# A change to a kernel

A Trainium2 kernel in raw Bass. Each change is traced through the code before it is run; then its result is given, and at the end why.

## The inputs

From the reference program:

~~~python
D_MODEL = 1024
BATCH = 1
SEQ = 256
DEPTH = 1
NORM_EPS = 1e-6
D_FF = 2816
ATTN_HEAD_DIM = 64
ATTN_HEADS_PER_GROUP = 4
ATTN_GROUPS = ((128, 1), (512, 4), (2048, 16))
N_ATTN_GROUPS = 3
ATTN_WIDTH = N_ATTN_GROUPS * ATTN_HEADS_PER_GROUP * ATTN_HEAD_DIM
ATTN_OUT_WIDTH = ATTN_HEADS_PER_GROUP * ATTN_HEAD_DIM
ROPE_THETA = 500000.0
ROPE_DIM = ATTN_HEAD_DIM // 4
RWKV_HEAD_DIM = 64
RWKV_WIDTH = D_MODEL
RWKV_HEADS = RWKV_WIDTH // RWKV_HEAD_DIM
DECAY_LORA = 64
ICLR_LORA = 64
GATE_LORA = 160
RWKV_GN_EPS = 64e-5
RWKV_STREAM = 3 * RWKV_WIDTH + DECAY_LORA + ICLR_LORA + GATE_LORA
IN_COLS = 3 * ATTN_WIDTH + RWKV_STREAM + 2 * D_MODEL
DEPTH_2 = 2
N_A_LAYERS = DEPTH_2 // 2
N_B_LAYERS = DEPTH_2 - N_A_LAYERS
RET_HEADS = 4
RET_QK_DIM = D_MODEL // RET_HEADS
RET_V_DIM = 2 * RET_QK_DIM
RET_CHUNK = 128
RET_ROT_BASE = 10000.0
ATT_HEADS = 8
ATT_HEAD_DIM = D_MODEL // ATT_HEADS
ROPE_DIM_2 = ATT_HEAD_DIM // 4
MOBA_BLOCK = 256
MOBA_TOPK = 3
MOBA_Q_CHUNK = 32
def setup_inputs(seed=0):
    out = dict(first_inputs(seed))
    for name, value in second_inputs(seed + 1).items():
        if name != "x":
            out[name + "_2"] = value
    return out
def setup_inputs(seed=0):
    import zlib
    import numpy as np
    out = dict(_drawn_inputs(seed))
    spreads = {}
    factors = {'gate_bias': 2.723,
     'rwkv_w2': 8.0,
     'kv_norm_2': 8.0,
     'attn_norm_2': 8.0,
     'router_group_b_2': 6.315,
     'router_expert_b_2': 6.409}
    for name, (base, spread) in spreads.items():
        noise = np.random.default_rng([zlib.crc32(name.encode()), seed]).standard_normal(out[name].shape)
        drawn = base * np.exp(spread * noise) if base else spread * noise
        out[name] = jnp.asarray(drawn.astype(out[name].dtype))
    for name, factor in factors.items():
        out[name] = (out[name] * factor).astype(out[name].dtype)
    return out
~~~

## The kernel

This version passes the check below. Parts that the changes do not touch are left out, as marked.

~~~python
from contextlib import ExitStack
import math
import numpy as np
import concourse.bass as bass
from concourse import mybir
F32 = mybir.dt.float32
F32R = mybir.dt.float32r
I32 = mybir.dt.int32
ALU = mybir.AluOpType
ACT = mybir.ActivationFunctionType
AX = mybir.AxisListType
P = 128
# ... lines 13 to 15 left out
KT = D // P
CH = 2048
CC = CH // KT
TW = CH // 2
RING = 3
AHEAD = 4
# ... lines 22 to 30 left out
RW_HEADS, RW_N = 16, 64
# ... lines 32 to 44 left out
PHASES = [
    ("ffn1", 3 * FFN_GROUPS),
# ... lines 47 to 53 left out
    ("ffn2", 3 * FFN_GROUPS),
# ... lines 55 to 68 left out
STORED = {"moe0": START["moe0"], "moba": START["moe0"] + EXPERT_CHUNKS * EXPERTS}
STORED["moe1"] = STORED["moba"] + START["moe1"] - START["moba_k"]
# ... lines 71 to 90 left out
ACC = {n: i for i, n in enumerate(
    ["ffn1", "dil_v", "gate_a", "gate_r", "attn_up", "rwkv_out", "mix_out", "ffn2", "ret_v0", "ret_v1",
     "ret_g0", "ret_g1", "ret_out", "moe0", "moba_v", "moba_out", "moe1"])}
NORM = {n: i for i, n in enumerate(["ffn1", "mix", "ffn2", "ret", "moe0", "moba", "moe1", "final"])}
ARRIVING = {n: KT * i for i, n in enumerate(["ffn1", "mix", "ffn2", "ret", "moba"])}
TURN = {n: i for i, n in enumerate(["ffn1", "mix", "ffn2", "ret", "moe0", "moba", "moe1"])}
GROUP0 = {"ffn1": 0, "ffn2": FFN_GROUPS}
# ... lines 98 to 108 left out
def weight_stream(w):
# ... lines 110 to 141 left out
    ret = w["ret_w_in_2"][0]
    cols(ret[:, :2 * D])
    for c in range(2 * D, 6 * D, D):
        rows(ret[:, c:c + D])
# ... lines 146 to 195 left out
CONST = {"ident": (0, P), "head_ones": (P, P)}
KEPT = 2 * P
_at = KEPT
for _name, _n in [("dil_swap", P), ("dil_cos", T), ("dil_sin", T), ("dil_mask0", 3 * P), ("dil_mask1", 3 * T),
# ... lines 200 to 202 left out
    if _name is None:
# ... lines 204 to 211 left out
def const_table():
# ... lines 213 to 218 left out
    put("head_ones", (i[:, None] // 64 == i[None] // 64))
# ... lines 220 to 257 left out
            decay.append(np.where(diff >= 0, np.exp(gamma * np.maximum(diff, 0)), 0.0) * RET_DK ** -0.5)
    put("ret_decay", np.concatenate(decay, 1))
    moe = np.concatenate([i[:, None] < i[None], np.broadcast_to(i[None], (P, P)), np.ones((P, P))], 1)
    return np.concatenate([c, moe.astype(np.float32)], 1)
class Steps:
    def __init__(self, eng, sem):
        self.eng, self.sem, self.n = eng, sem, 0
    def did(self, ins):
        ins.then_inc(self.sem, 1)
        self.n += 1
    def settle(self):
        self.eng.wait_ge(self.sem, self.n)
def two_blocks(nc, stream, params, consts, x_in, gate_bias, gains, out):
    ctx = ExitStack()
    with ctx:
        def sb(name, *shape):
            return ctx.enter_context(nc.sbuf_tensor(name, [P, *shape], F32))
        def sem(name):
            return ctx.enter_context(nc.semaphore(name))
        def sbr(name, *shape):
            return ctx.enter_context(nc.sbuf_tensor(name, [P, *shape], F32R))
        ring = sb("ring", RING, CH)
        w_high, w_low = sbr("w_high", AHEAD, TW), sbr("w_low", AHEAD, TW)
        x_high, x_low = sbr("x_high", 2 * KT, T), sbr("x_low", 2 * KT, T)
        hid_high, hid_low = (t[:, HID_TILE:HID_TILE + 4, :].rearrange("p (q f) t -> p q f t", q=2)
                             for t in (x_high, x_low))
        overflow_group = ctx.enter_context(nc.sbuf_tensor("overflow_group", [P, 2], I32))
        par = sb("par", NPARAM)
        con = sb("con", TABLES)
        x = sb("x", NT, D)
        small = sb("small", 224)
        NA = 12
        arena = sb("arena", NA, CH)
        ps = ctx.enter_context(nc.psum_tensor("ps", [P, 8, 512], F32))
        wk = [ps[:, b, :] for b in range(4)]
        acc = [ps[:, 4 + b, :] for b in range(4)]
        accf = ps[:, 4:8, :].rearrange("p b n -> p (b n)")
        wkf = ps[:, 0:4, :].rearrange("p b n -> p (b n)")
        def A(i, n=1):
            return arena[:, i:i + n, :].rearrange("p a n -> p (a n)")
        def con_(name):
            at, n = CONST[name]
            at = at if at < FIRST_END else at - FIRST_END + KEPT
            return con[:, at:at + n]
        def par_(name, n=KT):
            return par[:, PARAM[name]:PARAM[name] + n]
        ident = con_("ident")
        def norm_banks(name):
            return acc if name == "moba" else wk
        xn = A(NA - 1).rearrange("p (t d) -> p t d", t=NT)
        junk = A(NA - 2).rearrange("p (t d) -> p t d", t=NT)
        ss, std, rstd, ss_ret = (small[:, n:n + 2] for n in (0, 2, 4, 6))
        sil = A(NA - 2)[:, 0:1024].rearrange("p (a f t) -> p a f t", a=2, f=2)
        hidT = A(NA - 2)[:, 1024:2048].rearrange("p (a f t) -> p a f t", a=2, f=2)
        def tiles(t, i, n=1):
            return t[:, i:i + n, :].rearrange("p k t -> p (k t)").bitcast(F32)
        def slot(n):
            return ring[:, n, :] if n < RING else arena[:, n - RING, :]
        landed = [sem(f"chunk_landed{s}") for s in range(RING + DEEP)]
        w_high_ready, w_low_ready, tiles_used = sem("w_high_ready"), sem("w_low_ready"), sem("tiles_used")
        x_high_ready, x_low_ready = sem("x_high_ready"), sem("x_low_ready")
        hidden_whole, hidden_high = sem("hidden_whole"), sem("hidden_high")
        first_tables, second_tables = sem("first_tables"), sem("second_tables")
        x_loaded = [sem(f"x_loaded{t}") for t in range(NT)]
        tables_loaded, gain_loaded, bias_loaded = (sem(n) for n in ("tables_loaded", "gain_loaded", "bias_loaded"))
        acc_done, acc_read = sem("acc_done"), sem("acc_read")
        mid_sum, mid_std, mid_scaled = sem("mid_sum"), sem("mid_std"), sem("mid_scaled")
        norm_sum, norm_std, norm_scaled, norm_turned = (sem(n) for n in (
            "norm_sum", "norm_std", "norm_scaled", "norm_turned"))
        silu_done, hidden_ready = sem("silu_done"), sem("hidden_ready")
        rope_raw, rope_swapped, rope_used, rope_done = (sem(n) for n in (
            "rope_raw", "rope_swapped", "rope_used", "rope_done"))
        scores_ready, scores_read, bias_ready, exp_done, probs_ready, probs_turned, probsT_ready, heads_ready, \
            heads_read = (sem(n) for n in (
                "scores_ready", "scores_read", "bias_ready", "exp_done", "probs_ready", "probs_turned",
                "probsT_ready", "heads_ready", "heads_read"))
        dve_steps, act_steps = sem("dve_steps"), sem("act_steps")
        zeroed = sem("zeroed")
        lora_low, z_high, z_low, merge_high, merge_low, ret_high, ret_low = (sem(n) for n in (
            "lora_low", "z_high", "z_low", "merge_high", "merge_low", "ret_high", "ret_low"))
        z_copied, z_shifted = sem("z_copied"), sem("z_shifted")
        lora_act, lora_done, lora_by_act, lora_by_dve, lora_keys = (sem(n) for n in (
            "lora_act", "lora_done", "lora_by_act", "lora_by_dve", "lora_keys"))
        kk_squared, kk_summed, kk_root, kk_inverse, kk_spread, kk_done = (sem(n) for n in (
            "kk_squared", "kk_summed", "kk_root", "kk_inverse", "kk_spread", "kk_done"))
        cum_done, decays_done, rk_done, rk_summed, bonus_done, keys_decayed, r_done, v_turned, v_tok, bk_turned, \
            bk_tok = (sem(n) for n in (
                "cum_done", "decays_done", "rk_done", "rk_summed", "bonus_done", "keys_decayed", "r_done", "v_turned",
                "v_tok", "bk_turned", "bk_tok"))
        lane_pe = [sem(f"lane_pe{i}") for i in range(4)]
        lane_dve = [sem(f"lane_dve{i}") for i in range(4)]
        lane_act = [sem(f"lane_act{i}") for i in range(4)]
        lane_pool = [sem(f"lane_pool{i}") for i in range(4)]
        y_centred, y_squared, y_var, y_std, y_normed, y_turned, y_affine, z_done = (sem(n) for n in (
            "y_centred", "y_squared", "y_var", "y_std", "y_normed", "y_turned", "y_affine", "z_done"))
        x_scaled, rot_read, rot_done, rs_ready, rs_masked, o_ready, o_summed, o_std, o_normed, ret_y_done, ret_turned \
            = (sem(n) for n in (
# ... lines 355 to 386 left out
        class Att:
            def __init__(self, base, heads, groups, dh, scale, mask, q, k, v, outT):
                self.units = [(h, i) for h in range(heads) for i in range(NT)]
                self.base, self.groups, self.dh, self.scale = base, groups, dh, scale
# ... lines 391 to 410 left out
        MOBA_FIRST = 8
        HALF = MOBA_HEADS // 2
        both = slice(0, 3 * P)
# ... lines 414 to 424 left out
        AR = A(8, 2).rearrange("p (a s t) -> p a s t", s=2, t=P)
# ... lines 426 to 436 left out
        state = A(0)[:, 0:PAIRS * RW_N].rearrange("p (k n) -> p k n", k=PAIRS)
# ... lines 438 to 451 left out
        head_ones = con_("head_ones")
# ... lines 453 to 463 left out
        outs_high, outs_low = (t[:, 4:8, :].rearrange("p k t -> p (k t)") for t in (x_high, x_low))
# ... lines 465 to 473 left out
        def toks_of(b):
            return x_low[:, b, :] if b in (2, 3) else x_high[:, 2 + b % 4, :]
        gain_row = A(0)[:, 0:D]
        @block.sync
        def _(sp):
# ... lines 479 to 492 left out
            def fetch(c, source):
                if LAST_IN[c] is not None:
                    sp.wait_ge(w_low_ready, 2 * LAST_IN[c] + 2)
                sp.dma_start(slot(SLOT[c]), source).then_inc(landed[SLOT[c]], 16)
            def experts(l):
                c0, s0 = START[f"moe{l}"], STORED[f"moe{l}"]
                for n, (u, part) in enumerate(ORDER):
# ... lines 500 to 515 left out
            experts(0)
            for c in range(START["moba_k"], START["moe1"]):
                fetch(c, stream[c - START["moba_k"] + STORED["moba"]])
            experts(1)
            for tok in range(NT):
                sp.wait_ge(norm_scaled, NT * NORM["final"] + tok + 1)
                sp.dma_start(out[tok * P:tok * P + P, :], xn[:, tok, :]).then_inc(stored[tok], 16)
            for tok in range(NT):
                sp.wait_ge(stored[tok], 16)
        @block.gpsimd
        def _(pool):
            def low(t, turn=None):
                n = t + 1 - AHEAD
                pool.wait_ge(w_high_ready, t + 1 if turn is None else turn * 12 + (t + 1))
                if n > 0 or turn is not None:
                    pool.wait_ge(tiles_used, n if turn is None else turn * 12 + n)
                nc.gpsimd.tensor_tensor(w_low[:, t % AHEAD, :], slot(SLOT[t // 2])[:, t % 2 * TW:t % 2 * TW + TW],
                                        w_high[:, t % AHEAD, :].bitcast(F32), ALU.subtract).then_inc(w_low_ready, 1)
            end = 2 * START["moe0"]
            for t in range(12):
                low(t)
            before_solve = (2 * START["gate_a"] + AHEAD) // 12
            assert before_solve * 12 == 2 * START["gate_a"] + AHEAD
            with pool.Fori(1, before_solve) as i:
                for t in range(12):
                    low(t, i)
            for g in range(8):
                for st, lanes in solve_order(g):
                    if st != 2:
                        continue
                    for i in lanes:
                        pool.wait_ge(lane_dve[i], by_dve(g, 2))
                        nc.gpsimd.tensor_tensor(tT_[i], dT_[i], con_("ident_near"), ALU.add).then_inc(lane_pool[i], 1)
            with pool.Fori(before_solve, end // 12) as i:
                for t in range(12):
                    low(t, i)
            for t in range(end // 12 * 12, end):
                low(t)
            pool.wait_ge(w_low_ready, 2 * START["moba_k"])
            for t in range(2 * START["moba_k"], 2 * START["moe1"]):
                low(t)
        @block.tensor
        def _(pe):
            def wait_tile(t, turn=None):
                pe.wait_ge(w_low_ready, t + 1 if turn is None else turn * 12 + (t + 1))
            def project(t, dst, x0=0, turn=None, signal=True, rows=slice(0, P), k_tiles=KT, at=0, arriving=None):
                wait_tile(t, turn)
                for k in range(k_tiles):
                    if arriving is not None and k % 2 == 0:
                        pe.wait_ge(x_low_ready, arriving + k + 2)
                    w = slice(at + k * P, at + k * P + P)
                    for n, (wp, xp) in enumerate(((w_high, x_high), (w_high, x_low), (w_low, x_high))):
                        mm = pe.matmul(dst, wp[rows, t % AHEAD, w], xp[rows, x0 + k, :],
                                       start=(k == 0 and n == 0), stop=(k == k_tiles - 1 and n == 2))
                if signal:
                    mm.then_inc(tiles_used, 1)
                return mm
            def project_pair(t, bank, x0=0, turn=None, arriving=None):
                project(t, bank[:, 0:T], x0, turn, arriving=arriving)
                project(t + 1, bank[:, T:2 * T], x0, turn)
            def project2(c, bank, x0=0, turn=None, arriving=None):
                project_pair(2 * c, bank, x0, turn, arriving)
            def add_rows(t, high, low, first, last, use, width=D, turn=None):
                wait_tile(t, turn)
                for tok in range(NT):
                    ts = slice(tok * P, tok * P + P)
                    for n, (xp, wp) in enumerate(((high, w_high), (high, w_low), (low, w_high))):
                        for half in range(2):
                            b = 2 * tok + half
                            n0, n1 = half * 512, min(half * 512 + 512, width)
                            if first and n == 0 and use:
                                pe.wait_ge(acc_read, 4 * (use - 1) + b + 1)
                            mm = pe.matmul(acc[b][:, 0:n1 - n0], xp[:, ts], wp[:, t % AHEAD, n0:n1],
                                           start=(first and n == 0), stop=(last and n == 2))
                            if last and n == 2 and b < 3:
                                mm.then_inc(acc_done, 1)
                mm.then_inc(tiles_used, 1)
            def accumulate(name, c, n, x0=0, width=D, pairs_ready=None, between=None):
                for j in range(2 * n):
                    if between and j in between:
                        between[j]()
                    if pairs_ready and j % 2 == 0:
                        pe.wait_ge(pairs_ready, j // 2 + 1)
                    at = (x0 + j) % (2 * KT)
                    add_rows(2 * c + j, x_high[:, at, :], x_low[:, at, :], j == 0, j == 2 * n - 1,
                             ACC[name], width)
            def busy(n, bank):
                for _ in range(n):
                    pe.matmul(bank[:, 0:2 * P], ident, con[:, 0:2 * P], start=True, stop=True)
            def norm(name):
                n = NORM[name]
                busy({"ffn1": 8, "ret": 14, "moba": 2}.get(name, 5), wk[3])
                banks = norm_banks(name)
                for tok in range(NT):
                    pe.wait_ge(norm_scaled, NT * n + tok + 1)
                    for k in range(KT):
                        at = k % 2 * T + tok * P
                        mm = pe.transpose(banks[k // 2][:, at:at + P], xn[:, tok, k * P:k * P + P], ident)
                        if tok == 1:
                            mm.then_inc(norm_turned, 1)
            def before_x(name):
                return ARRIVING[name]
            def gated_block(name, groups, before_down=None):
                c0, g0 = START[name], GROUP0[name]
                def gate_up(c, q, turn=None, arriving=None):
                    project2(c, wk[q], 0, turn, arriving)
                    project2(c + 1, wk[2 + q], 0, turn)
                def down(c, q, g, first=False, last=False, turn=None):
                    pe.wait_ge(hidden_ready, g0 + g + 1 if turn is None else turn * 2 + (g0 + g + 1))
# ... lines 625 to 627 left out
                gate_up(c0, 0, arriving=before_x(name))
# ... lines 629 to 641 left out
            def rope(name, t0, n, x0, swap, arriving=None):
                base = ROPE0[name]
                def swapped(m):
                    pe.wait_ge(rope_raw, base + m + 1)
                    if base + m >= 2:
                        pe.wait_ge(rope_used, base + m - 1)
                    pe.matmul(wk[2 + m % 2], con_(swap), raw[:, m % 2, :], start=True, stop=True)\
                        .then_inc(rope_swapped, 1)
                for m in range(n):
                    project_pair(t0 + 2 * m, wk[m % 2], x0, arriving=None if m else arriving)
# ... lines 652 to 654 left out
            def s_ffn1():
                pe.wait_ge(tables_loaded, 32)
                norm("ffn1")
                gated_block("ffn1", FFN_GROUPS)
            def s_mix_in():
# ... lines 660 to 662 left out
                pe.wait_ge(acc_read, 4 * (ACC["ffn1"] + 1))
                project(t0, acc[0][:, 0:T], arriving=before_x("mix"))
# ... lines 665 to 669 left out
                for r in range(4):
# ... lines 671 to 675 left out
                    for f in range(2):
                        w = slice((2 * r + f) * P, (2 * r + f) * P + P)
                        for n, (wp, xp) in enumerate(((w_high, x_high), (w_high, x_low), (w_low, x_high))):
                            for bank, rows in ((wb, slice(0, 64)), (ab, slice(64, 128))):
                                mm = pe.matmul(bank[:, f * T:f * T + T], wp[rows, t_wa % AHEAD, w],
                                               xp[rows, LORA_TILE, :], start=(n == 0), stop=(n == 2))
                    mm.then_inc(tiles_used if r == 3 else lora_done, 1)
                wait_tile(t_g2)
                for r in range(4):
                    gb = (acc[2], acc[3], wk[0], wk[1])[r]
                    if r % 2 == 0:
                        pe.wait_ge(lora_by_act, r // 2 + 2)
                    for f in range(2):
                        w = slice((2 * r + f) * P, (2 * r + f) * P + P)
                        for rows, t, xt in ((slice(0, P), t_g, LORA_TILE + 1), (slice(0, P), t_g2, LORA_TILE + 2)):
                            for n, (wp, xp) in enumerate(((w_high, x_high), (w_high, x_low), (w_low, x_high))):
                                mm = pe.matmul(gb[:, f * T:f * T + T], wp[rows, t % AHEAD, w], xp[rows, xt, :],
                                               start=(t == t_g and n == 0), stop=(t == t_g2 and n == 2))
                                if r == 3 and f == 1 and n == 2 and t == t_g:
                                    mm.then_inc(tiles_used, 1)
                    mm.then_inc(tiles_used if r == 3 else lora_done, 1)
                pe.wait_ge(lora_by_act, 4)
                pe.wait_ge(lora_by_dve, 2)
                accumulate("dil_v", START["dil_v"], 4, 0, AQ)
                def scores(u):
                    h, i = a.units[u]
                    if u:
                        pe.wait_ge(scores_read, u)
                    w = P * (i + 1)
                    for g in range(a.groups):
                        mm = pe.matmul(wkf[:, g * w:g * w + w], a.q(h, g)[:, i * P:i * P + P], a.k(h, g)[:, 0:w],
                                       start=True, stop=True)
                    mm.then_inc(scores_ready, 1)
                def turn(u):
                    h, i = a.units[u]
                    pe.wait_ge(probs_ready, u + 1)
                    if u:
                        pe.wait_ge(probsT_ready, u)
                    else:
                        pe.wait_ge(acc_read, 4 * (ACC["dil_v"] + 1))
                    for b in range(a.width(i) // P):
                        mm = pe.transpose(accf[:, b * P:b * P + P], dil_prob[:, b * P:b * P + P], ident)
                    mm.then_inc(probs_turned, 1)
                def heads(u):
                    h, i = a.units[u]
                    n = a.width(i) // P
                    pe.wait_ge(probsT_ready, u + 1)
                    if u:
                        pe.wait_ge(heads_read, u)
                    row = 64 * (h % 2)
                    for b in range(n):
                        g, s = b // (i + 1), b % (i + 1)
                        mm = pe.matmul(acc[2][row:row + a.dh, 0:P], a.v(h, g, s), dil_probT[:, b * P:b * P + P],
                                       start=(b == 0), stop=(b == n - 1))
                    mm.then_inc(heads_ready, 1)
                def squares_summed(j):
                    pe.wait_ge(kk_squared, j + 1)
                    for n in range(4 * j, 4 * j + 4):
                        mm = pe.matmul(acc[3][:, 2 * n:2 * n + 2], AR[:, n, 0, :], head_ones[:, 0:P:RW_N],
                                       start=True, stop=True)
                    mm.then_inc(kk_summed, 1)
                def inverse_spread(j):
                    pe.wait_ge(kk_inverse, j + 1)
                    for n in range(4):
                        mm = pe.transpose(acc[3][:, n * P:n * P + P], kk_wide[:, n * P:n * P + P], ident)
                    mm.then_inc(kk_spread, 1)
                def turn_v(j):
                    pe.wait_ge(z_shifted, 2 + 8)
                    if j >= 2:
                        pe.wait_ge(v_tok, j - 1)
                    else:
                        pe.wait_ge(scores_read, 8)
                    for c in range(2):
                        for p in range(2):
                            at = (2 * c + p) * P
                            mm = pe.transpose(wk[j % 2][:, at:at + P], V8[:, 2 * j + p, c * P:c * P + P], ident)
                    mm.then_inc(v_turned, 1)
                for n in range(12):
                    if n < 8:
                        if n == 0:
                            pe.wait_ge(rope_done, 6)
                            pe.wait_ge(lora_by_dve, 4)
                            pe.wait_ge(rope_used, 6)
                        scores(n)
                    if 1 <= n <= 8:
                        turn(n - 1)
                    if 2 <= n <= 9:
                        heads(n - 2)
                    if 2 <= n <= 5:
                        squares_summed(n - 2)
                    if 6 <= n <= 9:
                        inverse_spread(n - 6)
                    if n == 9:
                        turn_v(0)
                        turn_v(1)
                    if n == 10:
                        turn_v(2)
                        turn_v(3)
                        rk_summed_at(0)
                    if n == 11:
                        rk_summed_at(1)
                        pe.wait_ge(probsT_ready, 8)
                        turn_bk(0, acc[0])
                        turn_bk(1, acc[1])
                    if n >= 2:
                        pe.wait_ge(z_shifted, 2 + n - 1)
                    project2(START["rkv"] + n, wk[2 + n % 2])
            def rk_summed_at(j):
# ... lines 784 to 790 left out
                pe.matmul(bank, head_ones, rk_part[:, j % 2].rearrange("p f t -> p (f t)"), start=True, stop=True)\
                    .then_inc(rk_summed, 1)
            def turn_bk(j, bank):
                pe.wait_ge(keys_decayed, j + 1)
                for n, src in enumerate((B8, KD8)):
# ... lines 796 to 799 left out
            def s_rwkv_solve():
# ... lines 801 to 836 left out
                def near_products(g, lanes):
                    for which in range(2):
                        for s in (0, 64):
                            for i in lanes:
                                p, rows, c, ts, hc = unit(g, i)
                                keys, decayed = B8[rows, p, c * P + s:c * P + s + 64], AR[rows, 2 * p + c, 0, s:s + 64]
                                l, r = ((keys, decayed), (decayed, keys))[which]
                                mm(acc[i][s:s + 64, which * 64:which * 64 + 64], l, r)
                def score_products(g, lanes):
                    for i in lanes:
                        p, rows, c, ts, hc = unit(g, i)
                        mm(wk[i][:, 0:256], KD8[rows, p, ts], AR[rows, 2 * p + c].rearrange("p s t -> p (s t)"))
                    for i in lanes:
                        p, rows, c, ts, hc = unit(g, i)
                        mm(wk[i][:, 256:384], B8[rows, p, ts], AR[rows, 2 * p + c, 1, :]).then_inc(lane_pe[i], 1)
                def products(g, st, i):
# ... lines 853 to 857 left out
                    decayed_a, decayed_r = AR[rows, 2 * p + c, 0, :], AR[rows, 2 * p + c, 1, :]
# ... lines 859 to 944 left out
            def s_ffn2():
                norm("ffn2")
                gated_block("ffn2", FFN_GROUPS)
            def s_ret():
                norm("ret")
                for m in range(8):
                    if m >= 4:
                        pe.wait_ge(rot_read, m - 3)
                    project2(START["ret_qk"] + m, wk[m % 4], arriving=before_x("ret") if m == 0 else None)
# ... lines 954 to 1002 left out
            def s_moe(l):
# ... lines 1004 to 1035 left out
                def expand(bank, u, at, part):
                    t = t0 + at + part
                    high, low = picked(x_high, u // PER_GROUP), picked(x_low, u // PER_GROUP)
                    wait_tile(t)
                    for n in range(2):
                        k = slice((2 * part + n) * P, (2 * part + n) * P + P)
                        w = slice(n * D_EXPERT, n * D_EXPERT + D_EXPERT)
                        pe.matmul(bank, high[:, k], w_high[:, t % AHEAD, w], start=(part == 0 and n == 0), stop=False)
                        pe.matmul(bank, high[:, k], w_low[:, t % AHEAD, w], start=False, stop=False)
                        mm = pe.matmul(bank, low[:, k], w_high[:, t % AHEAD, w], start=False, stop=(part == 3 and n == 1))
# ... lines 1046 to 1061 left out
                def down(u, parts):
# ... lines 1063 to 1067 left out
                    high, low = turned_hidden(x_high), turned_hidden(x_low)
                    for part in parts:
# ... lines 1070 to 1072 left out
                        for n, (hp, wp) in enumerate(((high, w_high), (high, w_low), (low, w_high))):
                            for half in range(2):
                                cols = slice(half * 512, half * 512 + 512)
                                mm = pe.matmul(wk[2 + half], hp[:, f], wp[:, t % AHEAD, cols],
# ... lines 1077 to 1132 left out
            def s_moba():
                norm("moba")
                rope("moba_k", 2 * START["moba_k"], 4, 0, "moba_swap", before_x("moba"))
                pe.wait_ge(x_low_ready, before_x("moba") + 2 * KT)
                accumulate("moba_v", START["moba_v"], 4)
                t0, base, u0 = 2 * START["moba_q"], ROPE0["moba_q"], MOBA_FIRST
                def swapped(m):
                    pe.wait_ge(rope_raw, base + m + 1)
                    pe.wait_ge(rope_used, base + m - 1)
                    pe.matmul(wk[2 + m % 2], con_("moba_swap"), raw[:, m % 2, :], start=True, stop=True)\
                        .then_inc(rope_swapped, 1)
                def scores(h):
                    pe.wait_ge(rope_done, base + h // 2 + 1)
                    if h == HALF:
                        pe.wait_ge(rope_raw, base + 4)
# ... lines 1148 to 1153 left out
                def turn(h):
                    pe.wait_ge(probs_ready, u0 + h + 1)
                    if h == HALF:
                        pe.wait_ge(rope_used, base + 4)
# ... lines 1158 to 1235 left out
        def _(act):
            own = Steps(act, act_steps)
            split_next = [0]
            def split(t, turn=None):
                c, n = t // 2, t + 1 - AHEAD
                v = 16 * ROUND[c]
                if t % 2 == 0:
                    act.wait_ge(landed[SLOT[c]], v if turn is None else turn * 32 + v)
                if n > 0:
                    act.wait_ge(tiles_used, n if turn is None else turn * 12 + n)
                nc.scalar.activation(w_high[:, t % AHEAD, :], slot(SLOT[c])[:, t % 2 * TW:t % 2 * TW + TW], ACT.Copy)\
# ... lines 1247 to 1254 left out
            def norm(name, prev):
# ... lines 1256 to 1258 left out
                for tok in range(NT):
                    if prev is None:
# ... lines 1261 to 1268 left out
            def norm_gain(name, outs):
                n, base = TURN[name], ARRIVING[name]
                for m, (gain, x0) in enumerate(outs):
                    for k in range(KT):
                        act.wait_ge(norm_turned, KT * n + (k | 1) + 1)
                        if m:
                            act.wait_ge(x_low_ready, base + (k | 1) + 1)
                        bank = norm_banks(name)[k // 2]
                        nc.scalar.activation(x_high[:, x0 + k, :], bank[:, k % 2 * T:k % 2 * T + T], ACT.Copy,
                                             scale=par_(gain)[:, k:k + 1]).then_inc(x_high_ready, 1)
            def gated_block(name, groups):
                t0 = 2 * START[name]
                def silu(n, q, turn=None):
                    act.wait_ge(tiles_used, n if turn is None else turn * 12 + n)
# ... lines 1283 to 1300 left out
            def rope(name, t0, n, after=None):
                base = ROPE0[name]
                for m in range(n):
# ... lines 1304 to 1306 left out
                    if base + m >= 2:
                        act.wait_ge(rope_used, base + m - 1)
                    nc.scalar.activation(raw[:, m % 2, :], wk[m % 2], ACT.Copy).then_inc(rope_raw, 1)
            def s_ffn1():
                norm("ffn1", None)
                split_to(AHEAD)
                act.wait_ge(tables_loaded, 32)
                norm_gain("ffn1", [("ffn1_norm", 0)])
                gated_block("ffn1", FFN_GROUPS)
                used(2 * START["lora_qk"])
            def s_mix_in():
                t0, a = 2 * START["lora_qk"], dil
                def previous(s, bank, mus, rows=P):
                    if s >= 2:
                        act.wait_ge(z_shifted, s - 1)
                    for f, mu in enumerate(mus):
# ... lines 1323 to 1325 left out
                norm("mix", "ffn1")
# ... lines 1327 to 1356 left out
                for p in range(PAIRS):
                    if p == 2:
                        used(t0 + 18)
                    ins = nc.scalar.activation(AR[:, 2 * p:2 * p + 2, 1, :], A8[:, p, :].rearrange("p (c t) -> p c t", c=2),
# ... lines 1361 to 1381 left out
                for n in range(13):
# ... lines 1383 to 1392 left out
                    if 1 <= n <= 4:
                        act.wait_ge(z_shifted, n + 2)
                        for p in (2 * n - 2, 2 * n - 1):
                            ins = nc.scalar.activation(AR[:, 2 * p:2 * p + 2, 0, :],
# ... lines 1397 to 1452 left out
            def s_mix_out():
# ... lines 1454 to 1461 left out
                nc.scalar.activation(gvar, gvar, ACT.Sqrt, bias=small[:, 9:10], scale=1.0 / RW_N).then_inc(y_std, 1)
# ... lines 1463 to 1473 left out
                for b in range(4):
                    used(2 * START["gate_r"] + 2 * b + 2)
                    nc.scalar.activation(x_high[:, 2 * b:2 * b + 2, :], zT[:, 2 * b:2 * b + 2, :], ACT.Copy)\
# ... lines 1477 to 1481 left out
                for b in range(4):
                    act.wait_ge(merge_turned, b + 1)
                    nc.scalar.activation(x_high[:, 2 * b:2 * b + 2, :], wk[b].rearrange("p (k t) -> p k t", t=T), ACT.Copy)\
                        .then_inc(merge_high, 1)
                used(2 * START["ffn2"])
            def s_ffn2():
                norm("ffn2", "mix_out")
                act.dma_start(gain_row, gains[0:1, :].broadcast_to((P, D))).then_inc(gain_loaded, 16)
                act.dma_start(con[:, KEPT:KEPT + SECOND], consts[:, FIRST_END:NCONST]).then_inc(second_tables, 16)
                norm_gain("ffn2", [("ffn2_norm", 0)])
                gated_block("ffn2", FFN_GROUPS)
                used(2 * START["ret_qk"])
            def s_ret():
                nc.scalar.activation(small[:, 10:11], small[:, 8:9], ACT.Sqrt)
                for tok in range(NT):
                    act.wait_ge(acc_read, 4 * ACC["ffn2"] + 2 * tok + 2)
# ... lines 1498 to 1506 left out
                norm_gain("ret", [("ret_norm_2", 0)])
# ... lines 1508 to 1525 left out
                def copy(h):
# ... lines 1527 to 1529 left out
                    nc.scalar.activation(x_high[:, at:at + 4, :], bank, ACT.Copy).then_inc(ret_high, 1)
# ... lines 1531 to 1548 left out
            def s_moe(l):
# ... lines 1550 to 1560 left out
                def pick(b, half, bank):
                    act.wait_ge(gathered, 2 * (BLOCKS * l + b) + half + 1)
                    nc.scalar.activation(picked(x_high, b)[:, half * 512:half * 512 + 512], bank, ACT.Copy)\
# ... lines 1564 to 1567 left out
                def copy_turned(u):
                    act.wait_ge(expert_turned, UNITS * l + u + 1)
                    nc.scalar.activation(turned_hidden(x_high), wk[1], ACT.Copy).then_inc(expert_high, 1)
# ... lines 1571 to 1582 left out
                for n, t in ((0, x_high), (1, x_low)):
# ... lines 1584 to 1603 left out
            def s_moba():
                norm("moba", "moe0")
                norm_gain("moba", [("kv_norm_2", 0), ("attn_norm_2", KT)])
                rope("moba_k", 2 * START["moba_k"], 4)
                t0, base, u0 = 2 * START["moba_q"], ROPE0["moba_q"], MOBA_FIRST
                def copy_raw(m):
                    used(t0 + 2 * m + 2)
                    act.wait_ge(rope_used, base + m - 1)
# ... lines 1612 to 1640 left out
                evacuate(4)
                split_to(2 * START["moba_out"] + 2 + AHEAD - 1)
                evacuate(5)
                exps(6)
                split_to(2 * START["moba_out"] + 3 + AHEAD - 1)
                exps(7)
                split_to(2 * START["moba_out"] + 4 + AHEAD - 1)
                evacuate(6)
                split_to(2 * START["moba_out"] + 5 + AHEAD - 1)
                evacuate(7)
                moe_constants(1)
                used(2 * START["moe1"])
            def s_final():
                act.dma_start(gain_row, gains[1:2, :].broadcast_to((P, D))).then_inc(gain_loaded, 16)
                norm("final", "moe1")
            s_ffn1()
            s_mix_in()
            s_rwkv_solve()
            s_mix_out()
            s_ffn2()
            s_ret()
            s_moe(0)
            s_moba()
            s_moe(1)
            s_final()
        @block.vector
        def _(dve):
            own = Steps(dve, dve_steps)
            nc.vector.memset(small[:, 9:10], 64e-5)
            for n in range(4):
                nc.vector.memset(small[:, 12 + n:13 + n], 4.0 - n)
                nc.vector.memset(small[:, 200 + n:201 + n], float(n))
            nc.vector.memset(small[:, 8:9], EPS).then_inc(zeroed, 1)
            def norm(name, gain=None):
                n = NORM[name]
                for tok in range(NT):
                    dve.wait_ge(norm_std, NT * n + tok + 1)
                    own.did(nc.vector.reciprocal(rstd[:, tok:tok + 1], std[:, tok:tok + 1]))
                    own.settle()
                    if gain is not None:
                        nc.vector.scalar_tensor_tensor(out=xn[:, tok, :], in0=x[:, tok, :], scalar=rstd[:, tok:tok + 1],
                                                       in1=gain, op0=ALU.mult, op1=ALU.mult).then_inc(norm_scaled, 1)
                    else:
                        nc.vector.tensor_scalar(xn[:, tok, :], x[:, tok, :], rstd[:, tok:tok + 1], None, ALU.mult)\
                            .then_inc(norm_scaled, 1)
            def norm_gain(name, outs):
                n, base = TURN[name], ARRIVING[name]
                for m, (gain, x0) in enumerate(outs):
                    for k in range(KT):
                        dve.wait_ge(x_high_ready, base + 8 * m + (k | 1) + 1)
                        nc.vector.scalar_tensor_tensor(
                            out=x_low[:, x0 + k, :], in0=norm_banks(name)[k // 2][:, k % 2 * T:k % 2 * T + T],
                            scalar=par_(gain)[:, k:k + 1], in1=tiles(x_high, x0 + k), op0=ALU.mult,
                            op1=ALU.subtract).then_inc(x_low_ready, 1)
            def wait_acc(name, last_chunk, b):
                if b < 3:
                    dve.wait_ge(acc_done, 3 * ACC[name] + b + 1)
                else:
                    dve.wait_ge(tiles_used, 2 * (last_chunk + 1))
            def add_to_x(name, last_chunk, scale, gain=None):
                for b in range(4):
                    wait_acc(name, last_chunk, b)
                    part = x[:, b // 2, b % 2 * 512:b % 2 * 512 + 512]
                    nc.vector.scalar_tensor_tensor(out=part, in0=acc[b], scalar=scale, in1=part, op0=ALU.mult,
                                                   op1=ALU.add).then_inc(acc_read, 1)
                    if gain is not None and b % 2:
                        dve.wait_ge(acc_read, 4 * ACC[name] + b + 1)
                        nc.vector.tensor_tensor(xn[:, b // 2, :], x[:, b // 2, :], gain, ALU.mult).then_inc(x_scaled, 1)
            def gated_block(name, groups, scale, gain=None):
                c0, g0 = START[name], GROUP0[name]
                def hidden(c, q, g, turn=None):
                    n = g0 + g + 1
                    dve.wait_ge(tiles_used, 2 * (c + 1) if turn is None else turn * 12 + 2 * (c + 1))
                    dve.wait_ge(silu_done, n if turn is None else turn * 2 + n)
                    whole = hidT[:, q].rearrange("p f t -> p (f t)")
                    mul = nc.vector.tensor_tensor(whole, sil[:, q].rearrange("p f t -> p (f t)"), wk[2 + q], ALU.mult)
                    mul.then_inc(hidden_whole, 1)
                    dve.wait_ge(hidden_whole, n if turn is None else turn * 2 + n)
                    high = hid_high[:, q].rearrange("p f t -> p (f t)")
                    nc.vector.tensor_copy(high, whole).then_inc(hidden_high, 1)
                    dve.wait_ge(hidden_high, n if turn is None else turn * 2 + n)
                    nc.vector.tensor_tensor(hid_low[:, q].rearrange("p f t -> p (f t)"), whole, high.bitcast(F32),
                                            ALU.subtract).then_inc(hidden_ready, 1)
                hidden(c0 + 1, 0, 0)
                hidden(c0 + 3, 1, 1)
                with dve.Fori(0, (groups - 2) // 2) as i:
                    for q in range(2):
                        hidden(c0 + 6 + 3 * q, q, 2 + q, i)
                for j in range((groups - 2) // 2 * 2 + 2, groups):
                    hidden(c0 + 3 + 3 * (j - 1), j % 2, j)
                if gain is not None:
                    dve.wait_ge(gain_loaded, 16)
                add_to_x(name, c0 + 3 * groups - 1, scale, gain)
            def rope_one(name, m, dst, cos, sin):
                base = ROPE0[name]
                cs, sn = (con_(t).unsqueeze(1).broadcast_to((P, 2, T)) for t in (cos, sin))
                dve.wait_ge(rope_raw, base + m + 1)
                r = raw[:, m % 2, :].rearrange("p (f t) -> p f t", f=2)
                d = dst[:, 2 * m:2 * m + 2, :]
                tmp = turned[:, m % 2, :].rearrange("p (f t) -> p f t", f=2)
                own.did(nc.vector.tensor_tensor(d, r, cs, ALU.mult))
                dve.wait_ge(rope_swapped, base + m + 1)
# ... lines 1743 to 1745 left out
                dve.wait_ge(rope_used, base + m + 1)
# ... lines 1747 to 1752 left out
            def s_ffn1():
                norm("ffn1")
                dve.wait_ge(tables_loaded, 32)
                norm_gain("ffn1", [("ffn1_norm", 0)])
                gated_block("ffn1", FFN_GROUPS, 0.5)
            def shift(s, bank, outs, mus, rows=P):
                dve.wait_ge(z_copied, s + 1)
                for f, mu in enumerate(mus):
# ... lines 1761 to 1771 left out
            def receptance(j):
# ... lines 1773 to 1788 left out
                nc.vector.tensor_tensor(AR[:, four, 1, :], r_part[:, j % 2].rearrange("p f (c t) -> p (f c) t", c=2),
                                        by_chunk(2)[:, four, :], ALU.mult).then_inc(r_done, 1)
            def s_mix_in():
# ... lines 1792 to 1806 left out
                def lora_split():
                    dve.wait_ge(lora_act, 3)
                    high = x_high[:, LORA_TILE:LORA_TILE + 3, :]
                    op(nc.vector.tensor_copy(high, zlora))
                    ins = TT(x_low[:, LORA_TILE:LORA_TILE + 3, :], zlora, high.bitcast(F32), ALU.subtract)
# ... lines 1812 to 1854 left out
                def evacuate(u):
# ... lines 1856 to 1859 left out
                    op(nc.vector.tensor_copy(a.outT(x_high, h, i), bank))
                    TT(a.outT(x_low, h, i), bank, a.outT(x_high, h, i).bitcast(F32), ALU.subtract).then_inc(heads_read, 1)
# ... lines 1862 to 1865 left out
                def widen(j):
                    wide = kk_wide.rearrange("p (h n) -> p h n", n=RW_N)
                    nc.vector.tensor_copy(wide, kk_inv[:, 8 * j:8 * j + 8].unsqueeze(2).broadcast_to((P, 8, RW_N)))                        .then_inc(kk_inverse, 1)
# ... lines 1869 to 1873 left out
                def keys(j):
# ... lines 1875 to 1885 left out
                    STT(out=AR[:, n, 0, 1:P], in0=k4[:, :, 1:P], scalar=-1.0, in1=by_chunk(2)[:, n, 0:P - 1],
                        op0=ALU.mult, op1=ALU.mult)
                    STT(out=AR[:, n, 0, 0], in0=k4[:, :, 0], scalar=-1.0, in1=startf[:, n], op0=ALU.mult, op1=ALU.mult)
                    own.did(TT(part(A8, j), kk_part, part(A8, j), ALU.mult))
                    TT(chunks(1, j), chunks(1, j), AR[:, n, 1, :], ALU.mult)
# ... lines 1891 to 1961 left out
            def s_mix_out():
# ... lines 1963 to 1967 left out
                Y = A(6).rearrange("p (h n) -> p h n", n=RW_N)
                shape = (P, 2 * RW_HEADS, RW_N)
                op(nc.vector.tensor_reduce(gsum, Y, AX.X, ALU.add))
                op(nc.vector.tensor_scalar(gsum, gsum, 1.0 / RW_N, None, ALU.mult))
                nc.vector.tensor_tensor(Y, Y, gsum.unsqueeze(2).broadcast_to(shape), ALU.subtract).then_inc(y_centred, 1)
                dve.wait_ge(y_squared, 1)
                nc.vector.tensor_reduce(gvar, A(0).rearrange("p (h n) -> p h n", n=RW_N), AX.X, ALU.add)\
# ... lines 1975 to 1990 left out
                for b in range(4):
# ... lines 1992 to 1994 left out
                    nc.vector.tensor_tensor(x_low[:, 2 * b:2 * b + 2, :].rearrange("p k t -> p (k t)"),
                                            A(1)[:, b * 512:b * 512 + 512], tiles(x_high, 2 * b, 2),
# ... lines 1997 to 2013 left out
                for b in range(4):
                    dve.wait_ge(merge_high, b + 1)
                    nc.vector.tensor_tensor(x_low[:, 2 * b:2 * b + 2, :].rearrange("p k t -> p (k t)"), wk[b],
                                            tiles(x_high, 2 * b, 2), ALU.subtract).then_inc(merge_low, 1)
                add_to_x("mix_out", START["mix_out"] + 3, 1.0)
            def s_ffn2():
                norm("ffn2")
                norm_gain("ffn2", [("ffn2_norm", 0)])
                gated_block("ffn2", FFN_GROUPS, 0.5, gain_row)
            def s_ret():
# ... lines 2024 to 2026 left out
                dve.wait_ge(norm_sum, NT * (NORM["ret"] + 1))
# ... lines 2028 to 2030 left out
                dve.wait_ge(norm_std, NT * (NORM["ret"] + 1))
# ... lines 2032 to 2038 left out
                dve.wait_ge(norm_scaled, NT * NORM["ret"] + NT)
                for tok in range(NT):
                    nc.vector.tensor_scalar(x[:, tok, :], xn[:, tok, :], std[:, tok:tok + 1], None, ALU.mult)
                norm_gain("ret", [("ret_norm_2", 0)])
# ... lines 2043 to 2076 left out
                def low(h):
                    dve.wait_ge(ret_high, h + 1)
                    at = (4 * h + KT) % (2 * KT)
                    nc.vector.tensor_tensor(x_low[:, at:at + 4, :].rearrange("p k t -> p (k t)"),
                                            wkf[:, 1024 * (h % 2):1024 * (h % 2) + 1024], tiles(x_high, at, 4),
# ... lines 2082 to 2102 left out
            def low(t):
# ... lines 2104 to 2106 left out
                nc.vector.tensor_tensor(w_low[:, t % AHEAD, :], slot(SLOT[c])[:, t % 2 * TW:t % 2 * TW + TW],
                                        w_high[:, t % AHEAD, :].bitcast(F32), ALU.subtract).then_inc(w_low_ready, 1)
# ... lines 2109 to 2112 left out
            def s_moe(l):
# ... lines 2114 to 2169 left out
                def pick(b, half, bank):
# ... lines 2171 to 2173 left out
                    TT(picked(x_low, b)[:, cols], bank, picked(x_high, b)[:, cols].bitcast(F32), ALU.subtract)\
# ... lines 2175 to 2219 left out
                def low_turned(u):
                    dve.wait_ge(expert_high, UNITS * l + u + 1)
                    TT(turned_hidden(x_low), wk[1], turned_hidden(x_high).bitcast(F32), ALU.subtract)\
# ... lines 2223 to 2251 left out
            def s_moba():
                norm("moba")
                norm_gain("moba", [("kv_norm_2", 0), ("attn_norm_2", KT)])
# ... lines 2255 to 2283 left out
                def evacuate(h):
                    dve.wait_ge(heads_ready, u0 + h + 1)
                    bank = head_bank(h, "out")[:, 0:T]
                    own.did(nc.vector.tensor_copy(x_high[:, h, :], bank))
                    own.settle()
                    nc.vector.tensor_tensor(x_low[:, h, :], bank, x_high[:, h, :].bitcast(F32), ALU.subtract)\
# ... lines 2290 to 2348 left out
~~~

## The check

Each version is built for the chip and then run in the instruction-level simulator with its race detector on. The run must end, and the outputs must be finite and agree with the reference within bounds. A version can fail by a data race, a semaphore race, a deadlock, NaN or inf, wrong values, a read of memory that it has not written, or a refusal by the build. The simulator fills memory that was never written with NaN and refuses most reads of bytes that still belong to an earlier tile.

## Change 1, to the kernel above

~~~diff
--- before.py
+++ after.py
@@ -303,7 +303,7 @@
             return par[:, PARAM[name]:PARAM[name] + n]
         ident = con_("ident")
         def norm_banks(name):
-            return acc if name == "moba" else wk
+            return acc if name in ("ffn1", "ffn2", "ret", "moba") else wk
         xn = A(NA - 1).rearrange("p (t d) -> p t d", t=NT)
         junk = A(NA - 2).rearrange("p (t d) -> p t d", t=NT)
         ss, std, rstd, ss_ret = (small[:, n:n + 2] for n in (0, 2, 4, 6))
@@ -561,10 +561,12 @@
             def project(t, dst, x0=0, turn=None, signal=True, rows=slice(0, P), k_tiles=KT, at=0, arriving=None):
                 wait_tile(t, turn)
                 for k in range(k_tiles):
-                    if arriving is not None and k % 2 == 0:
-                        pe.wait_ge(x_low_ready, arriving + k + 2)
+                    if arriving is not None:
+                        pe.wait_ge(x_high_ready, arriving + k + 1)
                     w = slice(at + k * P, at + k * P + P)
-                    for n, (wp, xp) in enumerate(((w_high, x_high), (w_high, x_low), (w_low, x_high))):
+                    for n, (wp, xp) in enumerate(((w_high, x_high), (w_low, x_high), (w_high, x_low))):
+                        if arriving is not None and n == 2:
+                            pe.wait_ge(x_low_ready, arriving + k + 1)
                         mm = pe.matmul(dst, wp[rows, t % AHEAD, w], xp[rows, x0 + k, :],
                                        start=(k == 0 and n == 0), stop=(k == k_tiles - 1 and n == 2))
                 if signal:
@@ -1687,7 +1689,7 @@
                 n, base = TURN[name], ARRIVING[name]
                 for m, (gain, x0) in enumerate(outs):
                     for k in range(KT):
-                        dve.wait_ge(x_high_ready, base + 8 * m + (k | 1) + 1)
+                        dve.wait_ge(x_high_ready, base + 8 * m + k + 1)
                         nc.vector.scalar_tensor_tensor(
                             out=x_low[:, x0 + k, :], in0=norm_banks(name)[k // 2][:, k % 2 * T:k % 2 * T + T],
                             scalar=par_(gain)[:, k:k + 1], in1=tiles(x_high, x0 + k), op0=ALU.mult,
~~~

### Trace

1. Hunks.
 - `norm_banks`: ffn1, ffn2 and ret join moba in using `acc` (PSUM banks 4-7). Mix, moe0 and moe1 stay on `wk` (banks 0-3).
 - `project`: an arriving tile now waits per k on `x_high_ready >= arriving+k+1`, and before n==2 on `x_low_ready >= arriving+k+1`. Product order becomes hi·hi, wlow·xhigh, whigh·xlow.
 - DVE `norm_gain`: the wait threshold changes from `(k | 1) + 1` to `k + 1` on `x_high_ready`.

2. Does the new product order break accumulation? `start` is still k==0, n==0 and `stop` is still k==7, n==2. The same three products are summed, and `w_low` is covered by `wait_tile(t, turn)` ahead of the loop. Three products per k remain, so nothing is lost.

3. Are the new operand waits enough? For ffn1, arriving=0.
 - k=0: x_high>=1 covers tile 0 and x_low>=1 covers its residue.
 - k=3: both thresholds are 4. k=7: both are 8.
 - For moba, arriving=32. ACT writes m=0 tiles as counts 33..40 and DVE likewise, so k=7 waits for 40.
 - The second tile of a pair has no arriving wait, but PE is already past x_low>=8. Each operand is written before it is read.

4. Does project overwrite a bank still being read by the norm gain? The first ffn projection writes `wk[0]`, and the ffn norms now live in `acc`. Ret writes `wk[m % 4]` with its norm in `acc`. Mix writes `acc[0][:, 0:T]` with its norm in `wk`. Moba's rope writes wk and its norm is in acc. The banks are disjoint in all four cases, so starting at x_high>=1 does not hit a norm bank.

5. Is `acc` free when the transposes arrive?
 - ffn1: no earlier accumulation exists.
 - ffn2: DVE runs `add_to_x("mix_out", ...)` for b=0..3 and only then `norm("ffn2")`. Its `norm_scaled` increments follow `own.settle()`, after the four acc reads in DVE's strict FIFO. PE waits for `norm_scaled` before transposing.
 - ret: ACT waits `acc_read` per token, but DVE waits `norm_sum, NT * (NORM["ret"] + 1)` after finishing `add_to_x`. The instruction that increments `norm_scaled` is left out (1498-1506, 2028-2038), so this ordering is only partly visible.

6. Can the later `down` overwrite normalized data in acc? For ffn1 `use` is 0, so `add_rows` has no acc_read wait. PE has, however, passed x_low_ready>=8 in the first gate_up, and DVE's eighth read of acc precedes that increment. ACT's eighth read precedes DVE's. This closes, as it does for ffn2 and ret_v0.

7. Now the DVE threshold: who else is in the bank? Both loops use `norm_banks(name)[k // 2]` with columns `k % 2 * T`, so tiles 0 and 1 share one bank, across all 128 partitions.
 - ACT, m=0: k=0 reads acc[0][:, 0:256] and increments to 1. k=1 waits only on `norm_turned >= KT*n+2`, which k=0 had already required, so it starts at once on acc[0][:, 256:512].
 - Before: DVE k=0 waited for 2, so ACT had finished both halves.
 - After: DVE k=0 waits for 1 and reads acc[0][:, 0:256] while ACT k=1 reads the other half.
 - Does anything order ACT k=1 against DVE k=0? ACT's `x_low_ready` wait is under `if m:`, false here. DVE needs only count 1. Nothing does.

8. Trips: k=2 and k=3 are the same on bank 1 (DVE waits 3, ACT k=3 is free to run). k=6 and k=7 are the same on bank 3. Odd k closes: DVE at k=1 waits for 2, and ACT has moved to the next bank. So each of four banks has an exposed pair, in each of ffn1, mix, ffn2, ret and moba.

9. Does it matter that both are reads of disjoint columns? The Trainium skill's PSUM page says collisions are per bank × quadrant, include a ScalarE read with a VectorE read, hold for disjoint columns, and return wrong data with PSUM_COLLISION. The check names a PSUM bank conflict among data races. ACT's m=1 wait, `act.wait_ge(x_low_ready, base + (k | 1) + 1)`, protects no written bytes, since the output goes to x0+k with x0=KT. Its visible use is to keep ACT out of a bank DVE is reading. The removed `(k | 1)` was the other half of that discipline.

10. Other outcomes. Deadlock: in `norm_gain` ACT m=0 waits only for `norm_turned`, from PE transposes that stand ahead of the projections, and ACT m=1 waits on DVE only for its m=0 counts; DVE waits on ACT, and PE's projection waits on both, so there is no cycle. Values: the arithmetic is unchanged apart from sum order. No space grows and no operand kind changes.

11. Weighing: the bank conflict is met first, in ffn1's norm gain, where ACT k=1 follows immediately on the increment that releases DVE k=0. The doubt is only whether the race detector counts two reads. The forecast is a data race by PSUM bank conflict.

Verdict before the run: it fails with a data race (chance of passing: 16 in 100).

### Result

The version failed with a data race.

~~~text
PsumBankConflict: PSUM bank conflict (core 0): DVE READ(ps) and the earlier Activation READ(ps) both use PSUM bank 4, partitions 0-31, and nothing orders them: the earlier instruction is Activation instruction #11 and engine DVE is only synchronized with Activation instructions through #10.
Prior Instruction I-13439 : ACT Activation wait:S[norm_turned]>=2 out=[dt.float32r@x_high_set+256:[[4096, 128], [1, 256]]] in=[dt.float32@ps_set+2304:[[4096, 128], [1, 256]], 0, dt.float32@par_set+1:[[491, 128], [1, 1]], 0] func=ActivationFunctionType.Copy  update:S[x_high_ready]++1
Current Instruction I-16685 : DVE TensorScalarPtr wait:S[x_high_ready]>=1 out=[dt.float32r@x_low_set:[[4096, 128], [1, 256]]] in=[dt.float32@ps_set+2048:[[4096, 128], [1, 256]], dt.float32@par_set:[[491, 128], [1, 1]], dt.float32@x_high_set:[[4096, 128], [1, 256]]] op0=AluOpType.mult reverse0=False op1=AluOpType.subtract reverse1=False apply_transpose=False is_tensor_scalar_addr=False is_scalar_tensor_tensor=True is_tensor_tensor_scan=False negate_second_output=False  update:S[x_low_ready]++1
~~~

## Trying a fix

Step 7 found it: PSUM bank 4 is acc[0]; Activation #11 is the k=1 read at ps+2304, while DVE's k=0 read at ps+2048 waits only for x_high_ready>=1, so it knows Activation through #10. The wait must again count both readers of a bank, which (k | 1) + 1 does.

~~~diff
--- before.py
+++ after.py
@@ -1690,5 +1690,5 @@
                 for m, (gain, x0) in enumerate(outs):
                     for k in range(KT):
-                        dve.wait_ge(x_high_ready, base + 8 * m + k + 1)
+                        dve.wait_ge(x_high_ready, base + 8 * m + (k | 1) + 1)
                         nc.vector.scalar_tensor_tensor(
                             out=x_low[:, x0 + k, :], in0=norm_banks(name)[k // 2][:, k % 2 * T:k % 2 * T + T],
~~~

DVE k=0 now waits for x_high_ready>=2, so both Activation reads of bank 4 are ordered before it, and likewise for every later pair. The acc banks and the per-tile waits in project stay. No cycle arises, since Activation at m=0 never waits for DVE's `x_low_ready`, and at m=1 it waits only for DVE's m=0 counts. The remaining risk is an acc bank in ffn2 or ret whose earlier reader or writer stands in left-out lines, or a count raced by the new waits. Chance of passing: 77 in 100.

The patched version passed the check.

The patched version passed, so the conflict is gone and no second fault appeared behind it; it was not run on a chip. The patch cures the fault. It gives up the third hunk, and with it the overlap of DVE's even tile with ACT's odd tile in one bank. The `acc` banks and the per-tile waits in `project` stay, passed together but not tested alone. The printed lines show no other place to mend.

## Why change 1 failed

The deciding rule, from the Trainium skill's PSUM page, is that two engines may not use one bank × quadrant at the same time; two reads of disjoint columns count too. Before the change, `(k | 1) + 1` protected these lines: DVE entered a bank only after both ACT reads of it. A chip would be exposed to harm: the page measured such read pairs on trn2, with PSUM_COLLISION and mostly wrong data.

The trace in hindsight. Steps 7 and 8 decided it, and the message shows the pair that step 7 gave. One sentence of step 9 is false: the check as printed lists a data race but does not name a PSUM bank conflict. The forecast did not need it, since the PSUM page carries the rule. The failing run settles the doubt left in step 11: the checker does count two reads of disjoint columns as a conflict. That run stopped at the first pair, so it showed none of the other pairs that step 8 names; the restored wait covers them all, and the patched version passed. Step 5 rested on left-out lines for ret, namely which instruction increments `norm_scaled`. The pass of the patched version, which keeps ret in `acc`, shows no conflict there, though the printed lines still do not show what orders it.

To carry over. When a semaphore wait between two of TensorE, ScalarE and VectorE is loosened from per bank to per tile, list which tiles share a PSUM bank and a 32-partition quadrant. Check that the two engines cannot access that bank × quadrant at the same time, whether they read or write, and even where they only read disjoint columns.
